# A change to a kernel

A Trainium2 kernel in raw Bass. Each change is traced through the code before it is run; then its result is given, and at the end why.

## The inputs

From the reference program:

~~~python
D_MODEL = 1024
BATCH = 1
SEQ = 256
DEPTH = 1
HEAD_DIM = 64
DIFF_WIDTH = D_MODEL // 2
DIFF_V_DIM = 2 * HEAD_DIM
N_DIFF_HEADS = DIFF_WIDTH // DIFF_V_DIM
MOBA_WIDTH = D_MODEL - DIFF_WIDTH
N_MOBA_HEADS = MOBA_WIDTH // HEAD_DIM
MIX_WIDTH = DIFF_WIDTH + MOBA_WIDTH
DQ_COLS = N_DIFF_HEADS * 2 * HEAD_DIM
DK_COLS = N_DIFF_HEADS * 2 * HEAD_DIM
DV_COLS = N_DIFF_HEADS * DIFF_V_DIM
MQ_COLS = N_MOBA_HEADS * HEAD_DIM
MK_COLS = N_MOBA_HEADS * HEAD_DIM
MV_COLS = N_MOBA_HEADS * HEAD_DIM
IN_WIDTH = DQ_COLS + DK_COLS + DV_COLS + MQ_COLS + MK_COLS + MV_COLS
Q_BLOCK = 128
MOBA_Q_BLOCK = 64
MOBA_BLOCK = 256
MOBA_TOPK = 3
N_BUCKETS = 32
MAX_DISTANCE = 128
N_BIAS_HEADS = N_DIFF_HEADS + N_MOBA_HEADS
N_GROUPS = 4
EXPERTS_PER_GROUP = 8
N_EXPERTS = N_GROUPS * EXPERTS_PER_GROUP
EXPERT_TOPK = 2
EXPERT_FF = D_MODEL // 2
EPS = 1e-6
NEG = -1e30
kernel_name = "hymba_diff_moba_hmoe_block"
_drawn_inputs = setup_inputs
def setup_inputs(seed: int = 0) -> dict:
    key = jax.random.key(seed)
    ks = jax.random.split(key, 24)
    f32 = jnp.float32
    nrm = lambda k, shape, s: jax.random.normal(k, shape, f32) * s
    gain = lambda k, shape: 1.0 + 0.05 * jax.random.normal(k, shape, f32)
    d = D_MODEL
    return {
        "x": nrm(ks[0], (BATCH, SEQ, d), 1.0),
        "c": nrm(ks[1], (BATCH, d), 1.0),
        "w_ada": nrm(ks[2], (DEPTH, d, 6 * d), 0.5 * d ** -0.5),
        "b_ada": nrm(ks[3], (DEPTH, 6 * d), 0.01),
        "pre_mix_gain": gain(ks[4], (DEPTH, d)),
        "post_mix_gain": gain(ks[5], (DEPTH, d)),
        "pre_ffn_gain": gain(ks[6], (DEPTH, d)),
        "post_ffn_gain": gain(ks[7], (DEPTH, d)),
        "w_in": nrm(ks[8], (DEPTH, d, IN_WIDTH), d ** -0.5),
        "lambda_q1": nrm(ks[9], (DEPTH, HEAD_DIM), 0.1),
        "lambda_k1": nrm(ks[10], (DEPTH, HEAD_DIM), 0.1),
        "lambda_q2": nrm(ks[11], (DEPTH, HEAD_DIM), 0.1),
        "lambda_k2": nrm(ks[12], (DEPTH, HEAD_DIM), 0.1),
        "diff_head_gain": gain(ks[13], (DEPTH, DIFF_V_DIM)),
        "w_out": nrm(ks[14], (DEPTH, MIX_WIDTH, d), MIX_WIDTH ** -0.5),
        "rel_bias": nrm(ks[15], (N_BUCKETS, N_BIAS_HEADS), 0.5),
        "w_group": nrm(ks[16], (DEPTH, d, N_GROUPS), d ** -0.5),
        "b_group": nrm(ks[17], (DEPTH, N_GROUPS), 0.01),
        "w_expert": nrm(ks[18], (DEPTH, d, N_EXPERTS), d ** -0.5),
        "b_expert": nrm(ks[19], (DEPTH, N_EXPERTS), 0.01),
        "w_gate": nrm(ks[20], (DEPTH, N_EXPERTS, d, EXPERT_FF), d ** -0.5),
        "w_up": nrm(ks[21], (DEPTH, N_EXPERTS, d, EXPERT_FF), d ** -0.5),
        "w_down": nrm(ks[22], (DEPTH, N_EXPERTS, EXPERT_FF, d), EXPERT_FF ** -0.5),
    }
def setup_inputs(seed=0):
    import zlib
    import numpy as np
    out = dict(_drawn_inputs(seed))
    spreads = {}
    factors = {'post_ffn_gain': 4.15,
     'lambda_q1': 8.0,
     'lambda_k1': 2.767,
     'b_group': 3.262,
     'b_expert': 2.959}
    for name, (base, spread) in spreads.items():
        noise = np.random.default_rng([zlib.crc32(name.encode()), seed]).standard_normal(out[name].shape)
        drawn = base * np.exp(spread * noise) if base else spread * noise
        out[name] = jnp.asarray(drawn.astype(out[name].dtype))
    for name, factor in factors.items():
        out[name] = (out[name] * factor).astype(out[name].dtype)
    return out
~~~

## The kernel

This version passes the check below. Parts that the changes do not touch are left out, as marked.

~~~python
import math
from contextlib import ExitStack
import concourse.bass as bass
from concourse import mybir
P = 128
SEQ, D = 256, 1024
TT = SEQ // P
DC = D // P
HEAD = 64
N_DIFF, N_MOBA = 4, 8
N_BIAS = N_DIFF + N_MOBA
PAIRS = N_DIFF + N_MOBA // 2
N_BUCKETS, MAX_DISTANCE = 32, 128
N_GROUPS, PER_GROUP = 4, 8
N_EXPERTS = N_GROUPS * PER_GROUP
FF = D // 2
# ... lines 17 to 19 left out
UW = 2048
RING = 12
AHEAD = 2
UPE = 6
SPLITS = 4
SLOTS = 64
PASSES = SEQ // SLOTS
LAST_PAIR = N_EXPERTS // 2 - 1
SPARE = UPE + 3
# ... lines 29 to 39 left out
UNIT_AT = {u: n for n, u in enumerate(UNITS)}
ADA_ORDER = [u for u in UNITS if u[0] == "ada"]
# ... lines 42 to 59 left out
def build(nc, x, c, w_ada, b_ada, pre_mix_gain, post_mix_gain, pre_ffn_gain, post_ffn_gain, w_in,
# ... lines 61 to 65 left out
    with ctx:
        def sb(name, shape, dt=f32, at=ctx):
            return at.enter_context(nc.sbuf_tensor(name, shape, dt))
        def sem(name):
            return ctx.enter_context(nc.semaphore(name))
        W, WL = [], []
        for slot in range(RING):
            with nc.sbuf_tensor(f"W{slot}", [P, UW], f32) as w:
                W.append(w)
            WL.append(sb(f"WL{slot}", [P, UW], f32r))
        X = sb("X", [P, TT, D])
        with nc.sbuf_tensor("Hn", [P, TT, D], f32) as h:
            Hn = h
        HnL = sb("HnL", [P, UW], f32r)
# ... lines 80 to 84 left out
        before = sb("before", [P, P])
        slot_no = sb("slot_no", [P, 2 * SLOTS])
        num32 = sb("num32", [P, TT, N_EXPERTS])
# ... lines 88 to 94 left out
        wr = sb("wr", [P, DC, N_GROUPS + N_EXPERTS])
        brow = sb("brow", [1, N_GROUPS + N_EXPERTS])
        LE = N_EXPERTS + 1
        PG = sb("PG", [P, LE, 4, TT])
        posm = PG[:, :, 0, :].rearrange("p e t -> p t e")
        def gates(part):
            return PG[:, 0:N_EXPERTS, 1 + part, :].rearrange("p e t -> p t e")
        cur = sb("cur", [P, 2, TT])
        cur16 = sb("cur16", [P, 2, 3, TT], bf16)
        gate16 = sb("gate16", [P, TT, N_EXPERTS], bf16)
        maxcnt = sb("maxcnt", [1, 1], i32)
        rt = sb("rt", [P, 10, TT, N_EXPERTS])
        logits = sb("logits", [P, TT, N_GROUPS + N_EXPERTS])
        early = ExitStack()
        toe = sb("toe", [P, N_BIAS, SEQ], at=early)
        S = sb("S", [P, 2, 2, 3 * P], at=early)
        PT = sb("PT", [P, 2, 3 * P], at=early)
        tabT = sb("tabT", [N_BIAS, N_BUCKETS], at=early)
        line = sb("line", [N_BIAS, 3 * P], at=early)
        gain = sb("gain", [P, 3, D], at=early)
        qkT = sb("qkT", [P, 16, SEQ], at=early)
        hT = sb("hT", [P, DC, SEQ], at=early)
        MOD = sb("MOD", [P, 6 * D], at=early)
# ... lines 118 to 123 left out
        WH = sb("WH", [P, SPLITS, UW], f32r)
# ... lines 125 to 130 left out
        YH = sb("YH", [P, D], f32r)
        YL = sb("YL", [P, D], f32r)
        OH = sb("OH", [P, 2, TT, 2 * SLOTS], bf16)
        ST = sb("ST", [P, 2, SEQ], f32r)
        gcol = sb("gcol", [P, 2])
        junk = W[0][:, 0:D]
        PS = ctx.enter_context(nc.psum_tensor("PS", [P, 8, 512], f32))
        OUT = PS[:, 0:4, :].rearrange("p (t n) f -> p t (n f)", t=TT)
        ACC = PS[:, 4:8, :].rearrange("p (t n) f -> p t (n f)", t=TT)
        line_dram = nc.dram_tensor("line_dram", [N_BIAS, 3 * P], f32).ap()
        unit_in = [sem(f"unit_in{s}") for s in range(RING)]
        spare_in = sem("spare_in")
        ada_used, first_used, win_used = sem("ada_used"), sem("first_used"), sem("win_used")
        c_mm, gain_mm, gcol_ready, scale_mm, scale_ready, shift_mm, shift_ready, hT_act, hT_dve = (
            sem(n) for n in ("c_mm", "gain_mm", "gcol_ready", "scale_mm", "scale_ready", "shift_mm", "shift_ready", "hT_act", "hT_dve"))
        xT_mm = sem("xT_mm")
        c_in, x_in, ada_b_in, ada_b_rest, pre_gain_in, gain_in, tab_in, lam_in = (
            sem(n) for n in ("c_in", "x_in", "ada_b_in", "ada_b_rest", "pre_gain_in", "gain_in", "tab_in", "lam_in"))
        router_in, hgain_in, line_out, toe_in = (sem(n) for n in ("router_in", "hgain_in", "line_out", "toe_in"))
        mod_zero, rest_zero, consts, table_set, pool_step = (sem(n) for n in ("mod_zero", "rest_zero", "consts", "table_set", "pool_step"))
        c_silu, mod_mm, mod_row = (sem(n) for n in ("c_silu", "mod_mm", "mod_row"))
        stat_sq, stat_std, stat_inv = sem("stat_sq"), sem("stat_std"), sem("stat_inv")
        h_ready, hT_mm, hT_ready = sem("h_ready"), sem("hT_mm"), sem("hT_ready")
        proj_ready, lam_sum, lam_exp, lam_ready = (sem(n) for n in ("proj_ready", "lam_sum", "lam_exp", "lam_ready"))
        score_mm, score_read, negmax, exp_ready, prob_ready = (sem(n) for n in ("score_mm", "score_read", "negmax", "exp_ready", "prob_ready"))
        pt_mm, pt_ready, pv_mm, y_ready = (sem(n) for n in ("pt_mm", "pt_ready", "pv_mm", "y_ready"))
        sq_mm, rms_ready, inv_rms, diag_ready, rms_mm, ydiff_ready = (
            sem(n) for n in ("sq_mm", "rms_ready", "inv_rms", "diag_ready", "rms_mm", "ydiff_ready"))
# ... lines 159 to 165 stand in the diff
            sem(n) for n in ("gu_read", "gt_mm", "silu_ready", "hid_step", "hid_ready"))
        zero_ready, xh_ready, part_ready, rest_ready, h3_ready = (
            sem(n) for n in ("zero_ready", "xh_ready", "part_ready", "rest_ready", "h3_ready"))
        yh_ready, yl_ready, scat_mm = sem("yh_ready"), sem("yl_ready"), sem("scat_mm")
        gu_half, down_half, yh_half, yl_half = sem("gu_half"), sem("down_half"), sem("yh_half"), sem("yl_half")
        cur_ready, pass_shift, final_row, stored = sem("cur_ready"), sem("pass_shift"), sem("final_row"), sem("stored")
        final_scaled = sem("final_scaled")
        gained, warm = sem("gained"), sem("warm")
        block = ctx.enter_context(nc.Block())
        def projection_bank(b, half):
            return 4 + half if b == 1 else half
        def value_bank(g):
            return 6 + g % 2 if g < N_DIFF else 6
        def output_chunk(g):
            return g if g < N_DIFF else 4 + g
        CHUNKS = 4
        ON_TENSOR = (2, 3)
        def first_done(part, j):
            before_shift = DC - len(ON_TENSOR)
            if part == 1:
                return 2 * (j + 1) - (len(ON_TENSOR) if 2 * j >= ON_TENSOR[0] else 0)
            return before_shift + 2 * (j + 1) + (CHUNKS - 1 if j == DC // 2 - 1 else 0)
        def by_pairs(eng, pair):
            pair(0)
            with eng.Fori(1, LAST_PAIR) as i:
                pair(i)
            pair(LAST_PAIR)
        def most_tokens(eng):
            eng.wait_ge(placed, 1)
            return eng.value_load(maxcnt[0:1, 0:1], min_val=0, max_val=SEQ)
        def more_passes(eng, most, one_pass, p=1):
            with eng.If(most > SLOTS * p):
                one_pass(p)
                if p + 1 < PASSES:
                    more_passes(eng, most, one_pass, p + 1)
        def all_passes(eng, one_pass):
            one_pass(0)
            more_passes(eng, most_tokens(eng), one_pass)
        def experts_before(i, odd, p):
            return i * 2 + (odd + N_EXPERTS * p)
        def units_before(i, odd, p, u):
            return i * (2 * UPE) + (UPE * odd + u + N_EXPERTS * UPE * p)
        def turn_in_pass(i, odd):
            return odd if isinstance(i, int) and i == 0 else 2
        def ahead(i, odd, u, p):
# ... lines 211 to 216 stand in the diff
            return p == 0 and isinstance(i, int) and i == 0 and UPE * odd + u == SPARE
        def unit_arrived(eng, i, odd, u, p):
            if is_spare(i, odd, u, p):
                eng.wait_ge(spare_in, 16)
                return
            fills = uses_of(BASE + UPE * odd + u) + (N_EXPERTS // 2) * p - (UPE * odd + u == SPARE)
            eng.wait_ge(unit_in[ring_slot(odd, u)], i * 16 + 16 * fills)
        def unit_source(e, u):
            if u < 4:
                w = (w_gate, w_up)[u // 2]
                v = w.rearrange("l e (h k p) f -> h (l e) p k f", p=P, h=2)[u % 2]
            else:
                v = w_down.rearrange("l e (h k p) f -> h (l e) p k f", p=P, h=2)[u - 4]
            return v[bass.ds(e, 1)].rearrange("a p k f -> p (a k) f")
        @block.sync
        def _(sp):
            def load(n, source):
                k = source.shape[1]
                sp.dma_start(W[slot_of(n)][:].rearrange("p (k f) -> p k f", k=k), source).then_inc(unit_in[slot_of(n)], 16)
            def wait_reader(n):
                kind, a, b = UNITS[n]
                if kind == "first" and a == 1 and 2 * b in ON_TENSOR:
                    sp.wait_ge(scale_mm, 1)
                elif kind == "first":
                    sp.wait_ge(first_used, first_done(a, b))
                elif kind == "ada":
                    sp.wait_ge(ada_used, ADA_ORDER.index(UNITS[n]) + 1)
                elif kind == "win":
# ... lines 245 to 247 left out
            for n, (kind, a, b) in enumerate(UNITS):
                if n >= RING:
                    wait_reader(n - RING)
                elif n >= AHEAD:
# ... lines 252 to 254 left out
                elif kind == "ada":
                    load(n, w_ada[0, b * P:(b + 1) * P, a * UW:(a + 1) * UW].rearrange("p (k f) -> p k f", k=1))
                elif kind == "win":
# ... lines 258 to 260 left out
            def stream(p):
                first = N_EXPERTS * p * UPE
                for u in range(2 * UPE):
                    if p == 0:
                        wait_reader(BASE + u - RING)
                    else:
                        sp.wait_ge(split_used, first + u + 1 - RING)
                    if p == 0 and u == SPARE:
                        load(BASE + u, unit_source(2 + u // UPE, u % UPE))
                    else:
                        load(BASE + u, unit_source(u // UPE, u % UPE))
                if p == 0:
                    sp.wait_ge(h3_ready, TT)
                    sp.dma_start(Hn[:].rearrange("p t (two f) -> p (t two) f", two=2), unit_source(SPARE // UPE, SPARE % UPE)).then_inc(spare_in, 16)
                    for u in range(2 * UPE):
                        if u != SPARE:
                            sp.wait_ge(split_used, u + 1)
                            load(BASE + u, unit_source(2 + u // UPE, u % UPE))
                with sp.Fori(2 if p == 0 else 1, N_EXPERTS // 2) as i:
                    for u in range(2 * UPE):
                        sp.wait_ge(split_used, i * (2 * UPE) + (first + u + 1 - RING))
                        load(BASE + u, unit_source(i * 2 + u // UPE, u % UPE))
# ... lines 283 to 291 left out
        def _(pool):
# ... lines 293 to 301 left out
            nc.gpsimd.iota(num32[:], pattern=[[0, TT], [1, N_EXPERTS]], base=-64, channel_multiplier=0,
# ... lines 303 to 319 left out
            pool.wait_ge(inv_rms, 1)
            n = N_DIFF * TT
            nc.gpsimd.tensor_tensor(diag, ident[:].rearrange("p (o q) -> p o q", o=1).to_broadcast([P, n, P]),
                                    st[:, 56:56 + n].rearrange("p (n o) -> p n o", o=1).to_broadcast([P, n, P]),
                                    ALU.mult).then_inc(diag_ready, 1)
            pool.wait_ge(gain_in, 48)
            pool.wait_ge(mod_row, 1)
            nc.gpsimd.tensor_tensor(MOD[:, 2 * D:3 * D], MOD[:, 2 * D:3 * D], gain[:, 1, :], ALU.mult).then_inc(gained, 1)
            pool.wait_ge(mod_row, 3)
            nc.gpsimd.tensor_tensor(MOD[:, 4 * D:5 * D], MOD[:, 4 * D:5 * D], gain[:, 2, :], ALU.mult).then_inc(gained, 1)
            pool.wait_ge(mod_row, 4)
            nc.gpsimd.tensor_tensor(G2[:], G2[:], MOD[:, 5 * D:], ALU.mult).then_inc(gained, 1)
            def column(e, buf):
                nc.gpsimd.tensor_copy(cur[:, buf, :], PG[:, bass.ds(e, 1), 0, :].rearrange("p e t -> p (e t)")).then_inc(cur_ready, 1)
            def prepare(e, buf, m, n):
                pool.wait_ge(cur_ready, m)
                if not isinstance(n, int) or n:
                    pool.wait_ge(onehot_ready, n * (TT + 1))
                column(e + 1, 1 - buf)
                for t in range(TT):
                    nc.gpsimd.tensor_scalar(OH[:, buf, t, :], slot_no[:], cur[:, buf, t:t + 1], None,
                                            ALU.is_equal).then_inc(onehot_ready, 1)
                nc.gpsimd.tensor_copy(cur16[:, buf, :, :], PG[:, bass.ds(e, 1), 1:4, :].rearrange("p e a t -> p (e a) t")).then_inc(onehot_ready, 1)
            def one_pass(p):
                at = (N_EXPERTS + 1) * p
                if p == 0:
                    pool.wait_ge(placed, 1)
                else:
# ... lines 348 to 353 stand in the diff
                with pool.Fori(1, N_EXPERTS // 2) as i:
# ... lines 355 to 361 stand in the diff
            def broadcast(row, n):
                return bass.AP(row.tensor, row.offset, [[0, P], [1, n]])
            with nc.allow_non_contiguous_dma(reason="small columns"):
                act.dma_start(cR, c.rearrange("b (k p) -> (b k) p", p=P)).then_inc(c_in, 16)
                act.dma_start(gainR, pre_mix_gain.rearrange("b (k p) -> (b k) p", p=P)).then_inc(pre_gain_in, 16)
                act.dma_start(scaleR, b_ada[:, D:2 * D].rearrange("b (k p) -> (b k) p", p=P)).then_inc(ada_b_in, 16)
                act.dma_start(shiftR, b_ada[:, 0:D].rearrange("b (k p) -> (b k) p", p=P)).then_inc(ada_b_in, 16)
                act.dma_start(X[:], x[0].rearrange("(t p) d -> p t d", p=P)).then_inc(x_in, 16)
                act.wait_ge(c_mm, 1)
                nc.scalar.activation(cS[:], PS[:, 0, 0:DC], ACT.Silu).then_inc(c_silu, 1)
                act.dma_start(tabT[:], rel_bias.rearrange("b h -> h b")).then_inc(tab_in, 16)
                act.wait_ge(rest_zero, 1)
                act.dma_start(MOD[0:1, 2 * D:], b_ada[:, 2 * D:]).then_inc(ada_b_rest, 16)
                act.wait_ge(gain_mm, 1)
                nc.scalar.copy(gcols[:], PS[:, 1, 0:DC]).then_inc(gcol_ready, 1)
            def root_mean(n, source, squares):
                nc.scalar.activation(squares, source, ACT.Square, accum_out=st[:, n:n + 1]).then_inc(stat_sq, 1)
                act.wait_ge(stat_sq, n + 1)
                nc.scalar.activation(st[:, n:n + 1], st[:, n:n + 1], ACT.Sqrt, bias=epsb[:], scale=1.0 / D).then_inc(stat_std, 1)
            act.wait_ge(x_in, 16)
            act.wait_ge(consts, 1)
            for t in range(TT):
                root_mean(t, X[:, t, :], Hn[:, t, :])
            for t in range(TT):
                act.wait_ge(stat_inv, t + 1)
                nc.scalar.mul(Hn[:, t, :], X[:, t, :], st[:, 48 + t:49 + t]).then_inc(h_ready, 1)
            act.wait_ge(xT_mm, 2 * TT)
            act.wait_ge(scale_ready, 1)
# ... lines 390 to 458 left out
            for g in range(N_DIFF, PAIRS):
# ... lines 460 to 470 left out
                into = MOD[:, part * D:(part + 1) * D]
                if part == 4:
                    nc.scalar.activation(into, PS[:, 0:2, :].rearrange("p b f -> p (b f)"), ACT.Identity,
                                         bias=ones[:, 0:1]).then_inc(mod_row, 1)
                else:
                    nc.scalar.copy(into, PS[:, 0:2, :].rearrange("p b f -> p (b f)")).then_inc(mod_row, 1)
# ... lines 477 to 480 left out
            for u in range(SPLITS):
                act.wait_ge(unit_in[ring_slot(0, u)], 16 * uses_of(BASE + u))
                nc.scalar.copy(WH[:, u, :], W[ring_slot(0, u)][:]).then_inc(hi_ready, 1)
# ... lines 484 to 507 left out
            def one_pass(p):
                if p:
                    act.wait_ge(scat_mm, N_EXPERTS * p)
                def split_high(i, odd, u):
                    if ahead(i, odd, u, p):
                        return
                    n = units_before(i, odd, p, u)
                    unit_arrived(act, i, odd, u, p)
                    if turn_in_pass(i, odd) or u >= SPLITS or p:
                        act.wait_ge(split_used, n + (1 - SPLITS))
                    source = Hn[:].rearrange("p t f -> p (t f)") if is_spare(i, odd, u, p) else W[ring_slot(odd, u)][:]
                    nc.scalar.copy(WH[:, (UPE * odd + u) % SPLITS, :], source).then_inc(hi_ready, 1)
                def output_high(buf, units):
                    act.wait_ge(split_used, units)
                    nc.scalar.mul(YH[:], PS[:, 2:4, :].rearrange("p b f -> p (b f)"),
                                  gcol[:, buf:buf + 1]).then_inc(yh_ready, 1)
                def tokens(n):
                    act.wait_ge(gather_mm, n + 1)
                    nc.scalar.copy(XT[:, :, 0, :], PS[:, 2, :].rearrange("p (k s) -> p k s", k=DC)).then_inc(xh_ready, 1)
                def gate_up(n):
                    act.wait_ge(split_used, n * UPE + 4)
                    nc.scalar.copy(GU[:], PS[:, 0:2, :].rearrange("p b f -> p (b f)")).then_inc(gu_read, 1)
                def last_half(n, half):
                    act.wait_ge(split_used, n * UPE + 2 * half + 2)
                    nc.scalar.copy(GU[:, half * FF:(half + 1) * FF], PS[:, half, :]).then_inc(gu_read if half else gu_half, 1)
                def last_output(half, units):
                    if half == 0:
                        act.wait_ge(down_half, p + 1)
                    else:
                        act.wait_ge(split_used, units)
                    nc.scalar.mul(YH[:, half * FF:(half + 1) * FF], PS[:, 2 + half, :], gcol[:, 1:2]).then_inc(yh_ready if half else yh_half, 1)
                def silu(n):
                    act.wait_ge(gt_mm, n + 1)
                    nc.scalar.activation(SG[:], PS[:, 0, 0:FC * SLOTS], ACT.Silu).then_inc(silu_ready, 1)
                def slots(n, buf, used):
                    act.wait_ge(prep_mm, n + 1)
                    if used:
                        act.wait_ge(scat_mm, n - 1)
                    nc.scalar.copy(ST[:, buf, :], PS[:, 1, :].bitcast(bf16)[:, 0:SEQ]).then_inc(scatT_ready, 1)
                    nc.scalar.copy(gcol[:, buf:buf + 1], PS[:, 1, SEQ:SEQ + 1]).then_inc(scatT_ready, 1)
                def pair(i):
                    for odd in (0, 1):
                        n = experts_before(i, odd, p)
# ... lines 551 to 560 stand in the diff
                        if turn:
                            output_high(1 - odd, units_before(i, odd, p, 0))
                        for u in (3, 4):
                            split_high(i, odd, u)
                        if is_last(i, odd):
                            last_half(n, 0)
                        split_high(i, odd, 5)
                        if is_last(i, odd):
                            last_half(n, 1)
                by_pairs(act, pair)
                end = N_EXPERTS * (p + 1)
                silu(end - 1)
                nc.scalar.activation(st[:, 14:15], epsb[:], ACT.Sqrt).then_inc(warm, 1)
                last_output(0, UPE * end)
                last_output(1, UPE * end)
                if p:
                    act.wait_ge(scat_mm, end)
            most = most_tokens(act)
            one_pass(0)
            more_passes(act, most, one_pass)
            act.wait_ge(scat_mm, N_EXPERTS)
            root_mean(6, ACC[:, 0, :], junk)
            act.wait_ge(final_scaled, 1)
            root_mean(7, ACC[:, 1, :], junk)
        @block.vector
        def _(dve):
            steps = [0]
            def link(ins):
# ... lines 589 to 591 left out
            def ada(n):
                _, a, k = ADA_ORDER[n]
                at = UNIT_AT[ADA_ORDER[n]]
                dve.wait_ge(unit_in[slot_of(at)], 16 * uses_of(at))
# ... lines 596 to 598 left out
                nc.vector.scalar_tensor_tensor(m, W[slot_of(at)][:, :], cS[:, k:k + 1], m,
                                               ALU.mult, ALU.add).then_inc(ada_used, 1)
            first_ops = [0]
            def first(part, k, begin, end):
                at = UNIT_AT["first", part, k // 2]
                dve.wait_ge(unit_in[slot_of(at)], 16)
# ... lines 605 to 608 left out
                if k == 0:
                    nc.vector.tensor_scalar(m, W[slot_of(at)][:, begin:end], cS[:, k:k + 1], None, ALU.mult).then_inc(first_used, 1)
                    return
                nc.vector.scalar_tensor_tensor(m, W[slot_of(at)][:, (k % 2) * D + begin:(k % 2) * D + end], cS[:, k:k + 1], m,
# ... lines 613 to 645 left out
            link(nc.vector.tensor_tensor(st[:, 12:13], st[:, 11:12], st[:, 10:11], ALU.subtract))
# ... lines 647 to 666 left out
            def probabilities(g):
# ... lines 668 to 674 left out
                for t, cols in ((0, slice(0, P)), (1, slice(P, 3 * P))):
                    for m in range(2):
# ... lines 677 to 683 left out
                        elif m == 1:
# ... lines 685 to 715 left out
            for u in range(SPLITS):
                dve.wait_ge(hi_ready, u + 1)
                nc.vector.tensor_tensor(WL[ring_slot(0, u)][:], W[ring_slot(0, u)][:], WH[:, u, :].bitcast(f32),
                                        ALU.subtract).then_inc(lo_ready, 1)
# ... lines 720 to 735 left out
            for t in range(TT):
                dve.wait_ge(hT_mm, 2 * (t + 1))
                dve.wait_ge(part_ready, t + 1)
                nc.vector.tensor_tensor(Hn[:, t, :], Hn[:, t, :], H3[:, 0, t, :], ALU.subtract).then_inc(rest_ready, 1)
# ... lines 740 to 756 left out
            nc.vector.tensor_tensor(g4(0), G, spread(gm, N_GROUPS), ALU.subtract).then_inc(group_sub, 1)
# ... lines 758 to 764 left out
            o1 = first_of(R[4], m1, 5, N_EXPERTS)
            link(nc.vector.scalar_tensor_tensor(R[7], o1, 3.0 * NEG, R[4], ALU.mult, ALU.add))
            link(nc.vector.tensor_reduce(m2, R[7], AX.X, ALU.max))
            nc.vector.tensor_tensor(d, m2, m1, ALU.subtract).then_inc(pair_sub, 1)
            o2 = first_of(R[7], m2, 8, N_EXPERTS)
# ... lines 770 to 774 left out
            link(nc.vector.tensor_scalar(t1, d, 1.0, None, ALU.add))
            link(nc.vector.reciprocal(t1, t1))
            link(nc.vector.tensor_tensor(t1, t1, gw, ALU.mult))
            link(nc.vector.tensor_tensor(d, d, t1, ALU.mult))
            link(nc.vector.tensor_tensor(R[6], o1, spread(t1, N_EXPERTS), ALU.mult))
            link(nc.vector.tensor_tensor(R[9], o2, spread(d, N_EXPERTS), ALU.mult))
            link(nc.vector.memset(PG[:], -1.0))
            link(nc.vector.memset(PG[:, :, 1:4, :], 0.0))
            link(nc.vector.tensor_tensor(R[3], R[6], R[9], ALU.add))
            for part in range(3):
                if part < 2:
                    link(nc.vector.tensor_copy(gate16[:], R[3]))
                    link(nc.vector.tensor_copy(gates(part), gate16[:]))
                    link(nc.vector.tensor_tensor(R[3], R[3], gates(part), ALU.subtract))
                else:
                    link(nc.vector.tensor_copy(gates(part), R[3]))
            dve.wait_ge(routed, 1)
            dve.wait_ge(pos_mm, 1)
            place = PS[:, 1, 0:TT * N_EXPERTS].rearrange("p (t n) -> p t n", t=TT)
            link(nc.vector.scalar_tensor_tensor(R[1], place, 1.0, R[2], ALU.add, ALU.mult))
            link(nc.vector.tensor_scalar(posm[:, :, 0:N_EXPERTS], R[1], -1.0, None, ALU.add))
            nc.vector.tensor_reduce(maxcnt[:], PS[0:1, 1, 64:64 + N_EXPERTS], AX.X, ALU.max).then_inc(placed, 1)
            for t in range(TT):
                dve.wait_ge(part_ready, TT + t + 1)
                nc.vector.tensor_tensor(H3[:, 2, t, :], Hn[:, t, :], H3[:, 1, t, :], ALU.subtract).then_inc(h3_ready, 1)
            def one_pass(p):
                if p:
                    dve.wait_ge(scat_mm, N_EXPERTS * p)
# ... lines 803 to 809 stand in the diff
                    source, low = W[ring_slot(odd, u)][:], WL[ring_slot(odd, u)][:]
                    if is_spare(i, odd, u, p):
                        source, low = Hn[:].rearrange("p t f -> p (t f)"), HnL[:]
                    nc.vector.tensor_tensor(low, source,
                                            WH[:, (UPE * odd + u) % SPLITS, :].bitcast(f32), ALU.subtract).then_inc(lo_ready, 1)
                def output_low(buf, done):
                    dve.wait_ge(yh_ready, done)
                    nc.vector.scalar_tensor_tensor(YL[:], PS[:, 2:4, :].rearrange("p b f -> p (b f)"), gcol[:, buf:buf + 1],
                                                   YH[:].bitcast(f32), ALU.mult, ALU.subtract).then_inc(yl_ready, 1)
                def last_output(half, done):
                    cols = slice(half * FF, (half + 1) * FF)
                    if half == 0:
                        dve.wait_ge(yh_half, p + 1)
                    else:
                        dve.wait_ge(yh_ready, done)
                    nc.vector.scalar_tensor_tensor(YL[:, cols], PS[:, 2 + half, :], gcol[:, 1:2], YH[:, cols].bitcast(f32),
                                                   ALU.mult, ALU.subtract).then_inc(yl_ready if half else yl_half, 1)
                def tokens_low(n):
                    dve.wait_ge(xh_ready, n + 1)
                    nc.vector.tensor_tensor(XT[:, :, 1, :], PS[:, 2, :].rearrange("p (k s) -> p k s", k=DC),
                                            XT[:, :, 0, :].bitcast(f32), ALU.subtract).then_inc(xt_ready, 1)
                def hidden(n):
                    whole = HID[:].rearrange("p k s -> p (k s)")
                    dve.wait_ge(silu_ready, n + 1)
                    nc.vector.tensor_tensor(HT[:, :, 0, :], SG[:].rearrange("p (k s) -> p k s", k=FC),
                                            PS[:, 0, FC * SLOTS:].rearrange("p (k s) -> p k s", k=FC), ALU.mult).then_inc(hid_step, 1)
                    nc.vector.tensor_tensor(whole, SG[:], PS[:, 0, FC * SLOTS:], ALU.mult).then_inc(hid_step, 1)
                    dve.wait_ge(hid_step, n * 2 + 2)
                    nc.vector.tensor_tensor(HT[:, :, 1, :], HID[:], HT[:, :, 0, :].bitcast(f32), ALU.subtract).then_inc(hid_ready, 1)
                def pair(i):
                    for odd in (0, 1):
# ... lines 841 to 845 left out
                        for u in (0, 1, 2):
                            split_low(i, odd, u)
                        if turn:
                            output_low(1 - odd, n)
                        for u in (3, 4):
                            split_low(i, odd, u)
                        if is_last(i, odd):
                            hidden(n)
                        split_low(i, odd, 5)
                by_pairs(dve, pair)
                last_output(0, N_EXPERTS * (p + 1))
                last_output(1, N_EXPERTS * (p + 1))
                if p:
                    dve.wait_ge(scat_mm, N_EXPERTS * (p + 1))
# ... lines 860 to 862 left out
            dve.wait_ge(scat_mm, N_EXPERTS)
# ... lines 864 to 875 left out
        def _(pe):
            def arrived(unit):
                at = UNIT_AT[unit]
                pe.wait_ge(unit_in[slot_of(at)], 16 * uses_of(at))
# ... lines 880 to 904 left out
            for k in ON_TENSOR:
                at = UNIT_AT["first", 1, k // 2]
                pe.wait_ge(unit_in[slot_of(at)], 16)
                for col in range(DC):
                    nc.tensor.matmul(PS[:, 2, col:col + 1], W[slot_of(at)][:, (k % 2) * D + col * P:(k % 2) * D + (col + 1) * P], cS[:, k:k + 1],
# ... lines 910 to 929 left out
            def first_projection():
                for upper in range(2):
                    arrived(("win", 0, upper))
                    w = W[slot_of(UNIT_AT["win", 0, upper])]
# ... lines 934 to 944 left out
            def projection(b, half):
# ... lines 946 to 949 left out
                w = [W[slot_of(UNIT_AT["win", b, k // 4])][:, (k % 4) * 512:(k % 4 + 1) * 512] for k in range(DC)]
# ... lines 951 to 1055 left out
            def project_out(t, rows, begin, end):
                for k in rows:
                    arrived(("wout", k // 2, 0))
                    for half in range(2):
                        wo = W[slot_of(UNIT_AT["wout", k // 2, 0])][:, (k % 2) * D + half * 512:(k % 2) * D + half * 512 + 512]
# ... lines 1061 to 1084 left out
            E = N_EXPERTS
# ... lines 1086 to 1095 left out
            def one_pass(p):
# ... lines 1097 to 1100 left out
                    for k in range(DC):
                        for t in range(TT):
                            for part in range(3):
                                last = nc.tensor.matmul(PS[:, 2, k * SLOTS:(k + 1) * SLOTS], H3[:, part, t, k * P:(k + 1) * P],
                                                        OH[:, buf, t, 0:SLOTS], start=(t == 0 and part == 0),
                                                        stop=(t == TT - 1 and part == 2))
                    last.then_inc(gather_mm, 1)
                def transpose_gate_up(n, blocks=range(2 * FC)):
                    pe.wait_ge(gu_read, n + 1)
                    for q in blocks:
                        last = nc.tensor.matmul(PS[:, 0, q * SLOTS:(q + 1) * SLOTS], GU[:, q * P:(q + 1) * P], stack2[:],
                                                start=True, stop=True)
                    last.then_inc(gt_mm, 1)
                def prepare(n, buf):
                    pe.wait_ge(onehot_ready, (n + 1) * (TT + 1))
                    for t in range(TT):
                        nc.tensor.transpose(PS[:, 1, :].bitcast(bf16)[:, t * P:(t + 1) * P], OH[:, buf, t, :], ident16[:])
                    for t in range(TT):
                        for part in range(3):
                            last = nc.tensor.matmul(PS[:, 1, SEQ:SEQ + 1], OH[:, buf, t, :], cur16[:, buf, part, t:t + 1],
                                                    start=(t == 0 and part == 0), stop=(t == TT - 1 and part == 2))
                    last.then_inc(prep_mm, 1)
                def scatter(n, buf):
                    for y, ready in ((YH, yh_ready), (YL, yl_ready)):
                        pe.wait_ge(ready, n + 1)
                        for t in range(TT):
                            for half in range(2):
                                last = nc.tensor.matmul(PS[:, 4 + 2 * t + half, :], ST[:, buf, t * P:(t + 1) * P],
# ... lines 1129 to 1137 stand in the diff
                            last = nc.tensor.matmul(PS[:, bank, :], lhsT, w[:, q * 512:(q + 1) * 512],
                                                    start=begin, stop=end)
                    last.then_inc(split_used, 1)
                def transpose_last_gate():
                    pe.wait_ge(gu_half, p + 1)
                    for q in range(FC):
                        nc.tensor.matmul(PS[:, 0, q * SLOTS:(q + 1) * SLOTS], GU[:, q * P:(q + 1) * P], stack2[:],
                                         start=True, stop=True)
                def last_down(n):
                    pe.wait_ge(hid_ready, n + 1)
# ... lines 1148 to 1154 stand in the diff
                                    at = kk * D + half * FF
                                    last = nc.tensor.matmul(PS[:, 2 + half, :], HT[:, k, :, :].rearrange("p a s -> p (a s)"),
                                                            w[:, at:at + FF], start=(k == 0 and high), stop=(k == FC - 1 and not high))
                        if half == 0:
                            last.then_inc(down_half, 1)
                    last.then_inc(split_used, 2)
                def last_scatter(n):
                    for half in range(2):
                        for y, ready, part in ((YH, yh_ready, yh_half), (YL, yl_ready, yl_half)):
                            if half == 0:
                                pe.wait_ge(part, p + 1)
                            else:
                                pe.wait_ge(ready, n + 1)
                            for t in range(TT):
                                last = nc.tensor.matmul(PS[:, 4 + 2 * t + half, :], ST[:, 1, t * P:(t + 1) * P],
                                                        y[:, half * FF:(half + 1) * FF],
                                                        start=False, stop=True, skip_group_check=True)
                    last.then_inc(scat_mm, 1)
                def gate_up(n, i, odd):
                    pe.wait_ge(xt_ready, n + 1)
                    pe.wait_ge(scatT_ready, n * 2 + 2)
                    for u in range(4):
                        if u == 3 and is_last(i, odd):
                            transpose_last_gate()
                        def into(q, high):
# ... lines 1180 to 1194 stand in the diff
                        turn = turn_in_pass(i, odd)
                        gather(n, odd, turn)
                        if turn:
                            transpose_gate_up(n - 1)
                        prepare(n, odd)
                        if turn == 2:
# ... lines 1201 to 1207 stand in the diff
                transpose_gate_up(end - 1, range(FC, 2 * FC))
                scatter(end - 2, 0)
                last_down(end - 1)
                last_scatter(end - 1)
            all_passes(pe, one_pass)
_INS = ["x", "c", "w_ada", "b_ada", "pre_mix_gain", "post_mix_gain", "pre_ffn_gain", "post_ffn_gain", "w_in",
        "lambda_q1", "lambda_k1", "lambda_q2", "lambda_k2", "diff_head_gain", "w_out", "rel_bias",
        "w_group", "b_group", "w_expert", "b_expert", "w_gate", "w_up", "w_down"]
_OUT = ((1, 256, 1024), "float32")
def kernel(**inputs):
    import numpy as _np
    import concourse.bacc as _bacc
    from concourse import mybir as _mybir
    from concourse.bass_utils import run_bass_kernel_spmd as _run
    nc = _bacc.Bacc("TRN2", target_bir_lowering=False, num_devices=1)
    arrays, args = {}, []
    for name in _INS:
        a = _np.ascontiguousarray(inputs[name])
        arrays[f"in_{name}_dram"] = a
        args.append(nc.dram_tensor(f"in_{name}_dram", a.shape, _mybir.dt.from_np(a.dtype), kind="ExternalInput").ap())
    args.append(nc.dram_tensor("out_0_dram", _OUT[0], _mybir.dt.from_np(_np.dtype(_OUT[1])), kind="ExternalOutput").ap())
    build(nc, *args)
    r = _run(nc, [arrays], core_ids=[0])
    return r.results[0]["out_0_dram"]
~~~

## The check

Each version is built for the chip and then run in the instruction-level simulator with its race detector on. The run must end, and the outputs must be finite and agree with the reference within bounds. A version can fail by a data race, a semaphore race, a deadlock, NaN or inf, wrong values, a read of memory that it has not written, or a refusal by the build. The simulator fills memory that was never written with NaN and refuses most reads of bytes that still belong to an earlier tile.

## Change 1, to the kernel above

~~~diff
--- before.py
+++ after.py
@@ -159,7 +159,7 @@
         out_mm, x2_ready, logit_mm, dve_step = (sem(n) for n in ("out_mm", "x2_ready", "logit_mm", "dve_step"))
         group_sub, group_exp, pair_sub, pair_exp = (sem(n) for n in ("group_sub", "group_exp", "pair_sub", "pair_exp"))
         routed, pos_mm, placed = (sem(n) for n in ("routed", "pos_mm", "placed"))
-        hi_ready, lo_ready, split_used = sem("hi_ready"), sem("lo_ready"), sem("split_used")
+        hi_ready, lo_ready, split_used, pool_lo = sem("hi_ready"), sem("lo_ready"), sem("split_used"), sem("pool_lo")
         onehot_ready, prep_mm, gather_mm, scatT_ready, xt_ready = (
             sem(n) for n in ("onehot_ready", "prep_mm", "gather_mm", "scatT_ready", "xt_ready"))
         gu_read, gt_mm, silu_ready, hid_step, hid_ready = (
@@ -211,6 +211,12 @@
             return isinstance(i, int) and i == 0 and odd == 0 and u < SPLITS and p == 0
         def is_last(i, odd):
             return isinstance(i, int) and i == LAST_PAIR and odd == 1
+        POOL_UNIT = 3
+        def on_pool(odd, u):
+            return odd == 1 and u == POOL_UNIT
+        def low_before(i, odd, p, u):
+            of_pair = UPE * odd + u - (1 if odd and u > POOL_UNIT else 0)
+            return i * (2 * UPE - 1) + (of_pair + (N_EXPERTS // 2) * (2 * UPE - 1) * p)
         def ring_slot(odd, u):
             return slot_of(BASE + UPE * odd + u)
         def is_spare(i, odd, u, p):
@@ -348,6 +354,11 @@
                     pool.wait_ge(pass_shift, p)
                     pool.wait_ge(prep_mm, N_EXPERTS * p)
                     pool.wait_ge(cur_ready, at)
+                def split_low(i):
+                    n = units_before(i, 1, p, POOL_UNIT)
+                    pool.wait_ge(hi_ready, n + 1)
+                    nc.gpsimd.tensor_tensor(WL[ring_slot(1, POOL_UNIT)][:], W[ring_slot(1, POOL_UNIT)][:],
+                                            WH[:, (UPE + POOL_UNIT) % SPLITS, :].bitcast(f32), ALU.subtract).then_inc(pool_lo, 1)
                 column(0, 0)
                 prepare(0, 0, at + 1, N_EXPERTS * p)
                 prepare(1, 1, at + 2, N_EXPERTS * p + 1)
@@ -355,7 +366,12 @@
                     for odd in (0, 1):
                         n = experts_before(i, odd, p)
                         pool.wait_ge(prep_mm, n - 1)
+                        if odd == 0:
+                            pass
                         prepare(i * 2 + odd, odd, i * 2 + (odd + 1 + at), n)
+                        if odd == 0:
+                            split_low(i - 1)
+                split_low(LAST_PAIR)
             all_passes(pool, one_pass)
         @block.scalar
         def _(act):
@@ -551,10 +567,10 @@
                         turn = turn_in_pass(i, odd)
                         if turn:
                             gate_up(n - 1)
+                        split_high(i, odd, 0)
                         tokens(n)
                         if turn:
                             silu(n - 1)
-                        split_high(i, odd, 0)
                         split_high(i, odd, 1)
                         slots(n, odd, turn == 2 or p)
                         split_high(i, odd, 2)
@@ -803,7 +819,7 @@
                     dve.wait_ge(onehot_ready, (TT + 1) * N_EXPERTS * p)
                     nc.vector.tensor_scalar(PG[:, :, 0, :], PG[:, :, 0, :], -float(SLOTS), None, ALU.add).then_inc(pass_shift, 1)
                 def split_low(i, odd, u):
-                    if ahead(i, odd, u, p):
+                    if ahead(i, odd, u, p) or on_pool(odd, u):
                         return
                     n = units_before(i, odd, p, u)
                     dve.wait_ge(hi_ready, n + 1)
@@ -1129,9 +1145,14 @@
                                                         y[:, half * 512:half * 512 + 512],
                                                         start=False, stop=True, skip_group_check=True)
                     last.then_inc(scat_mm, 1)
-                def unit(n, at, spare, outs):
+                def unit(n, at, spare, outs, i, odd, u):
                     for high in (True, False):
-                        pe.wait_ge(hi_ready if high else lo_ready, n + 1)
+                        if high:
+                            pe.wait_ge(hi_ready, n + 1)
+                        elif on_pool(odd, u):
+                            pe.wait_ge(pool_lo, i + ((N_EXPERTS // 2) * p + 1))
+                        else:
+                            pe.wait_ge(lo_ready, low_before(i, odd, p, u) + 1)
                         w = WH[:, at % SPLITS, :] if high else (HnL if spare else WL[ring_slot(0, at)])[:]
                         for q in range(4):
                             bank, lhsT, begin, end = outs(q, high)
@@ -1148,7 +1169,7 @@
                     for half in range(2):
                         for u in (4, 5):
                             for high in (True, False):
-                                pe.wait_ge(hi_ready if high else lo_ready, n * UPE + u + 1)
+                                pe.wait_ge(hi_ready if high else lo_ready, n * UPE + u + 1 if high else low_before(LAST_PAIR, 1, p, u) + 1)
                                 w = WH[:, (UPE + u) % SPLITS, :] if high else WL[ring_slot(0, UPE + u)][:]
                                 for kk in range(2):
                                     k = 2 * (u - 4) + kk
@@ -1180,15 +1201,15 @@
                             k = 4 * (u % 2) + q
                             return (u // 2, XT[:, k, :, :].rearrange("p a s -> p (a s)"),
                                     k == 0 and high, k == DC - 1 and not high)
-                        unit(n * UPE + u, UPE * odd + u, is_spare(i, odd, u, p), into)
-                def down(n, odd):
+                        unit(n * UPE + u, UPE * odd + u, is_spare(i, odd, u, p), into, i, odd, u)
+                def down(n, odd, i):
                     pe.wait_ge(hid_ready, n + 1)
                     for u in (4, 5):
                         def into(q, high):
                             k = 2 * (u - 4) + q // 2
                             return (2 + q % 2, HT[:, k, :, :].rearrange("p a s -> p (a s)"),
                                     k == 0 and high, k == FC - 1 and not high)
-                        unit(n * UPE + u, UPE * odd + u, False, into)
+                        unit(n * UPE + u, UPE * odd + u, False, into, i, odd, u)
                 def pair(i):
                     for odd in (0, 1):
                         n = experts_before(i, odd, p)
@@ -1201,7 +1222,7 @@
                             scatter(n - 2, odd)
                         if turn:
                             pe.wait_ge(xt_ready, n + 1)
-                            down(n - 1, 1 - odd)
+                            down(n - 1, 1 - odd, i if odd else i - 1)
                         gate_up(n, i, odd)
                 by_pairs(pe, pair)
                 end = N_EXPERTS * (p + 1)
~~~

### Trace

1. Hunks in order.
- Adds semaphore `pool_lo`.
- Adds `POOL_UNIT = 3`, `on_pool(odd, u)` (odd expert, unit 3, pair unit 9) and `low_before`, which counts 11 low parts per pair.
- Pool gains `split_low(i)`. It waits `hi_ready`, reads `W[ring_slot(1, 3)]` and `WH[:, 1, :]`, writes `WL[ring_slot(1, 3)]` and increments `pool_lo`.
- Pool calls it for pair `i - 1` after the even `prepare`, and once more after the loop.
- Scalar moves `split_high(i, odd, 0)` before `tokens(n)`.
- Vector's `split_low` returns for `on_pool`.
- PE's `unit` waits `pool_lo` for that unit and `low_before + 1` otherwise. `last_down` uses the new count.
- `down` takes `i`, and its caller passes `i if odd else i - 1`.

2. Count of `lo_ready`. In pass 0, pair 0, Vector makes units 0 to 3 early, then 4, 5, 6, 7, 8, 10, 11. For unit 8, `low_before` = 8 and the wait is 9, the ninth increment. For unit 10, `of_pair` = 9 and the wait is 10, the tenth. Pair 1 unit 0 gives 11 and waits 12. In the last pair, unit 11 gives 15*11+10 = 175 and waits 176 = 16*11. Pass 1 adds 176. Exact.

3. Count of `pool_lo`. PE waits `i + 1` in pass 0. Pool's calls come for pairs 0 to 14 inside the loop (i = 1 to 14 gives pairs 0 to 13 if the Fori end is exclusive), then `split_low(LAST_PAIR)`. `LAST_PAIR` = 15 and `N_EXPERTS // 2` = 16, so the loop `Fori(1, 16)` gives i = 1 to 15 and pairs 0 to 14, and the last call makes 16. The loop end settles the parenthesis: the count is right.

4. `down` operands. With `odd` = 1, the previous expert is the even one of the same pair i. With `odd` = 0, it is the odd one of i-1. Only units 4 and 5 go there. At i = 1, odd = 0, unit 4: pair 0, `of_pair` = 9, wait 10. This agrees with step 2.

5. Does Pool deadlock against PE? For i = 1, odd 0, n = 2: Pool waits `prep_mm` >= 1, prepares expert 2, then waits `hi_ready` >= 10 (unit 9). PE meanwhile runs expert 1: gather, prepare, then `gate_up` up to unit 9 low, which needs `pool_lo` >= 1. Scalar's split of unit 9 needs `split_used` >= 6, met before this. Expert 1's one-hots were prepared before the loop. Expert 2's are done before Pool blocks, and expert 3's are needed only later. The chain advances. The final pair is alike, without a later prepare.

6. Scalar reorder. `split_high(i, odd, 0)` for expert n waits `split_used` >= 6n-3. `gate_up(n - 1)` ahead of it has already waited 6(n-1)+4 = 6n-2. The WH slot it overwrites belonged to unit 6n-4, which PE has finished. The arrival of its W slot needs only `split_used` 6n-11. Nothing depends on `tokens(n)`. Closed.

7. Can WH slot 1 be overwritten while Pool reads it? Unit 13 is the next user (12+1, slot 1). Scalar waits `split_used` >= 13-3 = 10, so PE has finished unit 9, which needed `pool_lo` >= 1. Closed for the general pair.

8. W and WL. `with nc.sbuf_tensor(f"W{slot}"...)` exits before `WL.append(sb(...))`, so each WL lies on its W, and the low part is made in place. Likewise `HnL` (UW f32r, 8 KiB) follows the released `Hn` (2 x 1024 f32, 8 KiB) on the same bytes. For a middle pair such as i = 5, unit 69: Scalar waits the arrival, copies to WH and increments `hi_ready`. Pool waits 70, so it sees the DMA's data and follows Scalar's read. The refill waits `split_used` on unit 69. Sound.

9. Is the first pair different? `SPARE = UPE + 3` = 9, and `on_pool(1, 3)` is unit 9 too. In pass 0, pair 0, that unit is the spare. Its weights arrive in `Hn` under `spare_in`, and the ring slot gets expert 3's unit 3 early: `load(BASE + u, unit_source(2 + u // UPE, u % UPE))`. Vector's branch `source, low = Hn[...], HnL[:]` handled this, but the new early return makes it unreachable. Pool's `split_low(i - 1)` at i = 1 has no spare case.

10. What Pool does for pair 0: it waits `hi_ready` >= 10, reads W slot 1 (expert 3, unit 3), subtracts WH slot 1 (high part of expert 1, unit 3) and writes the result over W slot 1. Is the slot's DMA ordered before this? Scalar's `unit_arrived` returns after `eng.wait_ge(spare_in, 16)` for the spare and never waits `unit_in[ring_slot(1, 3)]`. The printed early splits wait only slots of units 0 to 3. PE waits `hi_ready` and `pool_lo`. Units 10 and 11 have their own semaphores.

11. Could `spare_in` cover it, since both DMAs are issued by SP, the slot load first? The Trainium skill's page "DMA: Bandwidth & Descriptors" states that completion is not FIFO per issuing engine, and that only the full 16 shows that all of a DMA's data landed. So no wait on that DMA's own semaphore orders the DMA write of slot 1 before Pool's read and write. The first wait on that slot's new fill is Scalar's at pair 1, unit 21. This may be an unordered pair of accesses, even if the load usually lands long before.

12. Values as well. PE at unit 9 of pair 0 takes `HnL if spare`, whose bytes still hold the whole unsplit weight. The product is high plus full, about twice the contribution. Pair 1, unit 21 then splits slot 1 after Pool has subtracted another expert's weights: expert 3's unit 3 is wrong too. These bytes were written, so it is not an unwritten read, and no NaN follows.

13. New operands: Pool reads and writes SBUF only, f32 in and f32r out, all from partition 0. The Trainium skill states no bar to it. Space does not grow.

14. Weighing: the counts, the reordering and the general pair hold. The special pair 0 breaks. The DMA write and Pool's access to W slot 1, if the detector takes them as unordered, are met during the run, before outputs are compared. The wrong weights for experts 1 and 3 would show only at the comparison, and are the alternative if the detector takes DMAs of one queue as ordered. The forecast is a data race.

Verdict before the run: it fails with a data race (chance of passing: 3 in 100).

### Result

The version read memory that it had not written, or went out of bounds.

~~~text
RuntimeError: Attempt to read data for sbuf tensor HnL (id: 32) accessed memory that's potentially conflicting with
  - Hn (line 77, 
~~~

## Trying a fix

Steps 9 and 12 found it: `HnL` (id 32) is what PE reads at unit 9, and `Hn`, placed at line 77, still owns the bytes. The message is cut after that. Pool must split `Hn` into `HnL`, in a call whose pair is the integer 0.

~~~diff
--- before.py
+++ after.py
@@ -358,9 +358,13 @@
                     n = units_before(i, 1, p, POOL_UNIT)
                     pool.wait_ge(hi_ready, n + 1)
-                    nc.gpsimd.tensor_tensor(WL[ring_slot(1, POOL_UNIT)][:], W[ring_slot(1, POOL_UNIT)][:],
+                    source, low = W[ring_slot(1, POOL_UNIT)][:], WL[ring_slot(1, POOL_UNIT)][:]
+                    if is_spare(i, 1, POOL_UNIT, p):
+                        source, low = Hn[:].rearrange("p t f -> p (t f)"), HnL[:]
+                    nc.gpsimd.tensor_tensor(low, source,
                                             WH[:, (UPE + POOL_UNIT) % SPLITS, :].bitcast(f32), ALU.subtract).then_inc(pool_lo, 1)
                 column(0, 0)
                 prepare(0, 0, at + 1, N_EXPERTS * p)
                 prepare(1, 1, at + 2, N_EXPERTS * p + 1)
+                split_low(0)
                 with pool.Fori(1, N_EXPERTS // 2) as i:
                     for odd in (0, 1):
@@ -370,7 +374,6 @@
                             pass
                         prepare(i * 2 + odd, odd, i * 2 + (odd + 1 + at), n)
-                        if odd == 0:
-                            split_low(i - 1)
-                split_low(LAST_PAIR)
+                        if odd == 1:
+                            split_low(i)
             all_passes(pool, one_pass)
         @block.scalar
~~~

Pair 0 now writes `HnL` from `Hn` after `hi_ready` 10, which follows `spare_in`, and leaves ring slot 1 alone. Calls for pairs 0 and 1 to 15 keep 16 `pool_lo` increments per pass. The new risk is a deadlock: Pool blocks on unit 9 before preparing expert 2i+2, but PE and Scalar reach that unit with one-hots already made. A fault hidden until now remains possible, yet the counts and WH reuse hold, so a pass is likely. Chance of passing: 88 in 100.

The patched version passed the check.

The run confirms the spare split through `HnL` and the shifted calls together, not each hunk alone; the patched version was not run on a chip. The patch cures the fault. It gives up Pool's lead: expert 2i+2 is prepared after pair i's split, not before. "Pool must split" is too strong: Vector could make unit 9 of pass 0, pair 0, with both counts adjusted. Peeling the loop's first iteration would keep the old order.

## Why change 1 failed

The check asks that bytes be written through the name that is read; a write through the older name over them does not serve. Before the change, Vector's spare branch, the sole printed writer of `HnL`, met this.

A chip would be harmed too (not run): `HnL` would hold the whole weight, and the ring slot, if expert 3's unit 3 had landed there by then, would have expert 1's high part subtracted from it. Both give finite wrong numbers.

The trace in hindsight. Step 12 went wrong, after step 9 had found the right lines. Step 12 says that the bytes "were written, so it is not an unwritten read", which assumed that a write through `Hn` serves a read through `HnL`. The check as stated also refuses a read of bytes that still belong to an earlier tile. Step 8 had set out that aliasing, and step 9 that the sole printed write to `HnL` was unreachable; together they give this refusal at PE's low read of unit 9.

Step 14 then ranked the race on that ring slot first. Its claim that the wrong weights would show only at the comparison is false as well, since PE's read of `HnL` is refused during the run. No printed wait on that DMA's own semaphore comes before Pool's access, but the message does not report the pair. In the patched version, in pass 0, pair 0, Pool works on `Hn` and `HnL`, and it first touches the ring slot in pair 1, whose fill Scalar awaits with `unit_in` before it increments the `hi_ready` that Pool awaits. The counts in steps 2 to 4 hold on recount.

To carry over. When one unit's work moves to another engine, check whether that unit is a special case with its own buffers, and whether the name the consumer reads still has a writer. With two names over the same bytes, a write through the older name does not satisfy this checker for a read through the newer one.
